# A change to a kernel

A Trainium2 kernel in raw Bass. Each change is traced through the code before it is run; then its result is given, and at the end why.

## The inputs

From the reference program:

~~~python
D_MODEL = 1024
BATCH = 1
SEQ = 256
DEPTH = 2
HEAD_DIM = 64
GROUP_HEADS = 4
GROUP_WIDTH = GROUP_HEADS * HEAD_DIM
N_GROUPS = 4
MIX_WIDTH = N_GROUPS * GROUP_WIDTH
ROPE_THETA = 10000.0
EPS = 1e-6
Q_BLOCK = 128
NEG = -1e30
MLA_Q_RANK = 192
MLA_KV_RANK = 128
MLA_NOPE = 64
MLA_ROPE = 32
MLA_V = 64
MLA_QK = MLA_NOPE + MLA_ROPE
SWA_KV_HEADS = 2
WINDOW = 128
MOBA_BLOCK = 256
MOBA_TOPK = 3
D_FF = 2816
CONV_WIDTH = 3
PLE_DIM = 256
SB_COLS = 3 * GROUP_WIDTH
MLA_COLS = MLA_Q_RANK + MLA_KV_RANK + MLA_ROPE
SWA_COLS = GROUP_WIDTH + 2 * SWA_KV_HEADS * HEAD_DIM
MOBA_COLS = 3 * GROUP_WIDTH
OFF_SB = 0
OFF_MLA = OFF_SB + SB_COLS
OFF_SWA = OFF_MLA + MLA_COLS
OFF_MOBA = OFF_SWA + SWA_COLS
N_IN = OFF_MOBA + MOBA_COLS
kernel_name = 'hybrid_parallel_head_groups_block'
_drawn_inputs = setup_inputs
def setup_inputs(seed: int = 0) -> dict:
    key = jax.random.key(seed)
    ks = jax.random.split(key, 32)
    f32 = jnp.float32
    def nrm(k, shape, fan_in):
        return jax.random.normal(k, shape, f32) * (fan_in ** -0.5)
    def gain(k, shape):
        return 1.0 + 0.05 * jax.random.normal(k, shape, f32)
    L = DEPTH
    return {
        'x': jax.random.normal(ks[0], (BATCH, SEQ, D_MODEL), f32),
        'p': jax.random.normal(ks[1], (DEPTH, BATCH, SEQ, PLE_DIM), f32),
        'positions': jnp.tile(jnp.arange(SEQ, dtype=jnp.int32)[None, :], (BATCH, 1)),
        'attn_norm': gain(ks[2], (L, D_MODEL)),
        'w_in': nrm(ks[3], (L, D_MODEL, N_IN), D_MODEL),
        'mla_q_norm': gain(ks[4], (L, MLA_Q_RANK)),
        'mla_w_uq': nrm(ks[5], (L, MLA_Q_RANK, GROUP_HEADS * MLA_QK), MLA_Q_RANK),
        'mla_kv_norm': gain(ks[6], (L, MLA_KV_RANK)),
        'mla_w_ukv': nrm(ks[7], (L, MLA_KV_RANK, GROUP_HEADS * (MLA_NOPE + MLA_V)), MLA_KV_RANK),
        'mla_q_gain': gain(ks[8], (L, MLA_QK)),
        'mla_k_gain': gain(ks[9], (L, MLA_QK)),
        'swa_q_gain': gain(ks[10], (L, HEAD_DIM)),
        'swa_k_gain': gain(ks[11], (L, HEAD_DIM)),
        'swa_sinks': 0.5 * jax.random.normal(ks[12], (L, GROUP_HEADS), f32),
        'moba_q_gain': gain(ks[13], (L, HEAD_DIM)),
        'moba_k_gain': gain(ks[14], (L, HEAD_DIM)),
        'group_norm': gain(ks[15], (L, MIX_WIDTH)),
        'w_o': nrm(ks[16], (L, MIX_WIDTH, D_MODEL), MIX_WIDTH * 2 * DEPTH),
        'ffn_norm': gain(ks[17], (L, D_MODEL)),
        'w_up': nrm(ks[18], (L, D_MODEL, 2 * D_FF), D_MODEL),
        'conv_w': nrm(ks[19], (L, CONV_WIDTH, 2 * D_FF), CONV_WIDTH),
        'conv_b': 0.01 * jax.random.normal(ks[20], (L, 2 * D_FF), f32),
        'w_down': nrm(ks[21], (L, D_FF, D_MODEL), D_FF * 2 * DEPTH),
        'ple_proj': nrm(ks[22], (L, PLE_DIM, D_MODEL), PLE_DIM * 2 * DEPTH),
        'ple_gate': nrm(ks[23], (L, D_MODEL, D_MODEL), D_MODEL),
    }
def setup_inputs(seed=0):
    import zlib
    import numpy as np
    out = dict(_drawn_inputs(seed))
    spreads = {}
    factors = {'mla_q_norm': 4.667,
     'mla_q_gain': 4.278,
     'mla_k_gain': 4.526,
     'swa_q_gain': 4.066,
     'swa_k_gain': 4.485,
     'swa_sinks': 64.0,
     'moba_q_gain': 4.8,
     'moba_k_gain': 4.567,
     'conv_b': 8.0}
    for name, (base, spread) in spreads.items():
        noise = np.random.default_rng([zlib.crc32(name.encode()), seed]).standard_normal(out[name].shape)
        drawn = base * np.exp(spread * noise) if base else spread * noise
        out[name] = __import__('jax').numpy.asarray(drawn.astype(out[name].dtype))
    for name, factor in factors.items():
        out[name] = (out[name] * factor).astype(out[name].dtype)
    return out
~~~

## The kernel

This version passes the check below. Parts that the changes do not touch are left out, as marked.

~~~python
from contextlib import ExitStack
import numpy as np
import concourse.bass as bass
from concourse import mybir
F32 = mybir.dt.float32
F32R = mybir.dt.float32r
BF16 = mybir.dt.bfloat16
I32 = mybir.dt.int32
ALU = mybir.AluOpType
ACT = mybir.ActivationFunctionType
AX = mybir.AxisListType
P = 128
# ... lines 13 to 27 left out
FT = DFF // P
# ... lines 29 to 44 left out
DEEP = 6
# ... lines 46 to 54 left out
GATE_ROWS = [(0, 2), (2, 2), (4, 2), (6, 1), (7, 1)]
U_WO = len(WIN_PARTS)
U_PROJ = U_WO + len(WO_ROWS)
U_FFN = U_PROJ + 1
U_POOL = U_FFN + 2
STEPS = FT // 2
SEVEN = (4, 6, 8)
FEW = len(SEVEN)
DVE_FROM = 3
def eights(s):
    return s - sum(f < s for f in SEVEN)
def unit_up(s, half):
    return U_FFN + 2 * s + half
WHOLE = (M_MLA_A, M_MLA_B, U_PROJ)
HIGHS, LOWS = [0], [0]
for _u in range(U_POOL):
    HIGHS.append(HIGHS[-1] + (_u not in WHOLE and _u != M_SWA_B))
    LOWS.append(LOWS[-1] + (_u not in WHOLE and _u != U_WO))
U_DOWN = U_FFN + 2 * STEPS
U_GATE = U_DOWN + STEPS
UNITS = U_GATE + len(GATE_ROWS)
EARLY = 2
assert UNITS % DEEP == 0
MAGIC = 1.5 * 2.0 ** 23
TWO_PI = [6.28125, 0.0019353071693331003, 1.0253691153482577e-11]
SLOT = 2048
UP_AT = 32
COLS = ([n * w for _, w, _, n in WIN_PARTS] + [n * D for _, n in WO_ROWS]
        + [SLOT] * (U_GATE - U_PROJ) + [n * D for _, n in GATE_ROWS])
assert len(COLS) == UNITS and max(COLS) == SLOT
_at = [0]
def _cols(n):
    _at[0] += n
    return _at[0] - n
ST_X = _cols(8)
ST_L = _cols(8)
ST_PE = _cols(2)
ST_M = _cols(32)
ST_B = _cols(32)
ST_S = _cols(24)
RS_MLA, RS_MOBA, RS_SWA = _cols(8), _cols(8), _cols(8)
MX = _cols(8)
NB = _cols(8)
SNK = _cols(8)
DENS = [_cols(8) for _ in range(3)]
RDEN = _cols(8)
ST_G = _cols(16)
ST_ALL = _at[0]
GROUP_ORDER = [SB, MLA, MOBA, SWA]
PER_LAYER = {
    "x_squared": 8, "roots": 15, "mean_ready": 2, "up_first": 1, "hn_ready": 4, "xT_ready": 12, "hT_ready": 4, "roots_wide": 1, "row_root": 1,
    "xT_high": 12, "xT_low": 12, "pr_ready": 6, "squared": 7, "sums_ready": 4, "ssk_ready": 1,
    "lat_done": 2, "lat_T": 2, "cT_ready": 2, "mla_up": 2, "mla_up_ready": 4, "v_ready": 6,
    "mla_qk": 2, "mla_T": 2, "mT_ready": 4, "rrow_ready": 1, "up_high": 2, "up_low": 2, "cT_low": 2, "proj_high": 2, "proj_low": 2, "mla_high": 1, "mla_low": 1, "mla_a_high": 1, "mla_a_low": 1, "sbq_high": 1, "sbq_low": 1, "moba_qk": 1,
    "moba_T": 2, "mobaT_ready": 6, "swa_qk": 1, "swa_T": 2, "swaT_ready": 6, "sbT_ready": 3,
    "scores_ready": 9, "upper_rows": 3, "softmax_bias": 9, "sink_arg": 3,
    "sink_exp": 1, "probs_ready": 24, "probs_T": 9, "pt_ready": 7, "pv_ready": 4, "o_copied": 4, "o_T": 4, "pt_last": 2,
    "out_low": 1, "group_out": 3, "group_sq": 8, "group_done": 4, "sb_z": 3, "sb_abs": 3, "sb_exp": 3,
    "sb_log": 3, "sb_soft": 3, "sp_high": 3, "sp_low": 3, "sb_minus": 3, "sb_probs": 3, "groups_T": 4, "mix_ready": 4, "mix_low": 4,
# ... lines 114 to 120 stand in the diff
}
PAIRED = (0, 2, 1, 3)
GROUPED = (0, 1, 2, 3)
EVEN_ODD = ((slice(0, HD), slice(0, H, 2)), (slice(HD, P), slice(1, H, 2)))
LOW_HIGH = ((slice(0, HD), slice(0, 2)), (slice(HD, P), slice(2, H)))
PART_BANKS = (5, 4, 6)
PART_COLS = (slice(512, 1024), slice(0, 512), slice(1024, 1536))
PARTS = 3
AT_START, AT_MIDDLE, AT_GATE = (4, 5, 6, 7), (0, 1, 2, 3), (4, 5, 6, 7)
PROJ_BANKS = (4, 6, 5, 7)
def part_heads(order, part):
    if part == 1:
        return slice(0, H)
    heads = order[part:part + 2]
    return slice(H + heads[0], H + heads[1] + 1, heads[1] - heads[0])
def build(nc, x_in, p_cols, positions, w_in, w_uq, w_ukv, attn_cols, norm_gains,
          small_gains, w_o, w_up, conv_cols, w_down, ple_proj, ple_gate, out):
    with ExitStack() as ctx:
        def sb(name, shape, dt=F32):
            return ctx.enter_context(nc.sbuf_tensor(name, shape, dt))
        def sem(name):
            return ctx.enter_context(nc.semaphore(name))
        with nc.sbuf_tensor("raw", [P, DEEP, SLOT], F32) as raw:
            pass
        wl = sb("wl", [P, DEEP, SLOT], F32R)
        wh0 = sb("wh0", [P, SLOT + UP_AT], F32R)
        rope_c = sb("rope_c", [P, TT, HD])
        ident_b = sb("ident_b", [P, P], BF16)
        inv_freq = sb("inv_freq", [P, HD // 2])
        wh1 = sb("wh1", [P, SLOT + UP_AT], F32R)
        rope_s = sb("rope_s", [P, TT, HD])
        causal = sb("causal", [P, P], BF16)
        gcol = sb("gcol", [P, DEPTH, KT])
        neg_half = sb("neg_half", [P, 16])
        wh2 = sb("wh2", [P, SLOT + UP_AT], F32R)
        neg_tri = sb("neg_tri", [P, P])
        above = sb("above", [P, P], BF16)
        sb("wh_edge", [P, 32])
        wh = (wh0, wh1, wh2)
        x = sb("x", [P, TT, D])
        with nc.sbuf_tensor("proj_h", [P, SLOT], F32R) as proj_h:
            pass
        hT = sb("hT", [P, KT, SEQ])
        with nc.sbuf_tensor("quarters", [P, 2, 1536], F32) as quarters:
# ... lines 165 to 170 left out
        with nc.sbuf_tensor("g_plain", [P, 2 * STEPS, 512], F32) as g_plain:
# ... lines 172 to 174 left out
        with nc.sbuf_tensor("g_late", [P, 2, STEPS - EARLY, 2, SEQ], F32R) as g_late:
# ... lines 176 to 178 left out
        with nc.sbuf_tensor("mT_r", [P, 2 * H * SEQ], F32R) as mT_r:
# ... lines 180 to 187 left out
        with nc.sbuf_tensor("pT_l", [P, 2, SEQ], F32R) as pT_l:
# ... lines 189 to 191 left out
        with nc.sbuf_tensor("a_high", [P, 2, 7 * P], F32R) as a_high:
            pass
        ng = sb("ng", [P, 2 * D])
        with nc.sbuf_tensor("uq_l", [P, 2, H * QK], F32R) as uq_l:
            pass
        uq = sb("uq", [P, 2, H * QK])
        with nc.sbuf_tensor("ukv_l", [P, H * 2 * HD], F32R) as ukv_l:
# ... lines 199 to 205 left out
        with nc.sbuf_tensor("pb_r", [P, 1536], F32R) as pb_r:
            pass
        pb = sb("pb", [P, 1536])
        with nc.sbuf_tensor("pt_r", [P, 1536], F32R) as pt_r:
# ... lines 210 to 234 left out
        def w_high(u):
            a = UP_AT if U_FFN <= u < U_DOWN else 0
            return wh[u % RING][:, a:a + SLOT]
# ... lines 238 to 245 left out
        def g_flat(s, first):
            n = 2 * EARLY + s - EARLY
            return g_plain[:, n if first else n + STEPS - EARLY]
# ... lines 249 to 253 left out
                                 for a in range(2))
        def mixed(high, g):
            return (gT_h if high else gT_l)[:, 0] if g == GROUP_ORDER[0] else (
                hT_h if high else hT_l)[:, 2 * g:2 * g + 2, :]
        cv = [pb[:, 0:1024].rearrange("p (a n) -> p a n", a=4),
              pt[:, 0:1024].rearrange("p (a n) -> p a n", a=4)]
        low_halves = [a[:, H:H + 2, :] for a in (qk_sb, qk_moba)]
        tmp2 = tmp[:].rearrange("p (t n) -> p t n", t=TT)
        raw_landed = [sem(f"raw_landed{n}") for n in range(DEEP)]
        h_made = sem("h_made")
        l_made = sem("l_made")
        ffn_l_made = sem("ffn_l_made")
        w_used = sem("w_used")
        x_landed = [sem(f"x_landed{t}") for t in range(TT)]
        pos_landed = sem("pos_landed")
        gcol_landed = sem("gcol_landed")
        out_landed = sem("out_landed")
        consts_made = sem("consts_made")
        signs_made = sem("signs_made")
        rope_arg, rope_sin = sem("rope_arg"), sem("rope_sin")
        rope_done = sem("rope_done")
        dve_step, pool_step = sem("dve_step"), sem("pool_step")
        F = {name: sem(name) for name in PER_LAYER}
        block = ctx.enter_context(nc.Block())
        def load_small(eng, layer):
            eng.dma_start(sg[:, 0:S_ALL], small_gains[layer].partition_broadcast(P)
                          ).then_inc(F["sg_landed"], 16)
            eng.dma_start(uq[:, 0, :], w_uq[layer][0:P, :]).then_inc(F["uq_landed"], 16)
            for rows in (slice(0, QR - P), slice(QR - P, P)):
                eng.dma_start(uq[rows, 1, :], w_uq[layer][P:QR, :]).then_inc(F["uq2_landed"], 16)
            eng.dma_start(ukv[:], w_ukv[layer]).then_inc(F["ukv_landed"], 16)
        def before(layer):
            return {name: layer * count for name, count in PER_LAYER.items()}
        def quarter(i):
            t, half = divmod(i, 2)
            return t, slice(half * 512, (half + 1) * 512)
        def stat(a, n=1):
            return st[:, a:a + n]
        def per_head(ap, width):
            return ap.unsqueeze(2).broadcast_to([P, ap.shape[1], width])
        def unit_done(eng, layer, u):
            eng.wait_ge(w_used, layer * UNITS + u + 1 + RING)
        def highs(layer, u):
            n = len(WHOLE) + 1
# ... lines 298 to 306 stand in the diff
                sp.dma_start(x[:, t, :], x_in[0, t * P:(t + 1) * P, :]).then_inc(x_landed[t], 16)
            for layer in range(DEPTH):
                base = before(layer)
                def load(src, u):
                    slot, k = u % DEEP, src.shape[1]
                    if layer or u >= DEEP:
                        sp.wait_ge(w_used, layer * UNITS + u - DEEP + 1 + RING)
                    sp.dma_start(raw[:, slot, 0:COLS[u]].rearrange("p (k n) -> p k n", k=k),
                                 src).then_inc(raw_landed[slot], 16)
                def rows(w, k, n):
                    return w[layer][k * P:(k + n) * P, :].rearrange("(k p) n -> p k n", p=P)
                def load_up(s, half):
                    w = w_up[layer].rearrange("(k p) n -> p k n", p=P)
                    c = s * 256 + half * DFF
                    load(w[:, :, c:c + 256], unit_up(s, half))
                for u, (c, w, k, n) in enumerate(WIN_PARTS):
                    load(rows(w_in, k, n)[:, :, c:c + w], u)
                    if layer == 0 and u == M_SB_K:
                        load_small(sp, 0)
                for n, (k, m) in enumerate(WO_ROWS):
                    load(rows(w_o, k, m), U_WO + n)
                load(rows(ple_proj, 0, 2), U_PROJ)
                for s in range(STEPS):
                    for half in range(2):
                        load_up(s, half)
                    if s == 2 and layer + 1 < DEPTH:
                        load_small(sp, layer + 1)
                for s in range(STEPS):
                    load(rows(w_down, 2 * s, 2), U_DOWN + s)
                for n, (k, m) in enumerate(GATE_ROWS):
                    load(rows(ple_gate, k, m), U_GATE + n)
            for i in range(4):
                t, c = quarter(i)
                sp.wait_ge(F["x_done"], 4 * (DEPTH - 1) + i + 1)
                sp.dma_start(out[0, t * P:(t + 1) * P, c], x[:, t, c]).then_inc(out_landed, 16)
            sp.wait_ge(out_landed, 16 * 4)
        @block.gpsimd
        def _(pool):
            for t, v in ((neg_half, -0.5), (ident, 0.0), (causal, 0.0), (above, 0.0),
                         (neg_tri, -1.0), (neg_ones, -1.0)):
                pool.memset(t[:], v).then_inc(consts_made, 1)
            for j in range(HD // 2):
                freq = float(np.float32(ROPE_THETA ** (-2.0 * j / HD)))
# ... lines 350 to 370 left out
            for layer in range(DEPTH):
                base = before(layer)
                def low(u, done=ffn_l_made):
                    slot, n = u % DEEP, COLS[u]
                    pool.wait_ge(h_made, highs(layer, u))
                    pool.tensor_tensor(wl[:, slot, 0:n], raw[:, slot, 0:n],
                                       w_high(u)[:, 0:n].bitcast(F32), ALU.subtract
# ... lines 378 to 417 left out
                def rope_angles():
# ... lines 419 to 428 left out
                    for length in TWO_PI:
                        chained(ts(part, turns, length, None, ALU.mult))
                        chained(tt(angle, angle, part, ALU.subtract))
# ... lines 432 to 434 left out
                    chained(tt(part, tmp[:, 0:64], part, ALU.subtract))
# ... lines 436 to 443 left out
                        pool.tensor_copy(rope_c32[:, :, a * 16:(a + 1) * 16],
                                         rope_c[:, :, 0:32:2])
                        last = pool.tensor_copy(rope_s32[:, :, a * 16:(a + 1) * 16],
                                                rope_s[:, :, a * 32:(a + 1) * 32:2])
                    last.then_inc(rope_done, 1)
                if layer == 0:
                    rope_angles()
                def make_tables():
                    for i, c in enumerate((S_SWAQ, S_SWAK, S_MOBAQ, S_MOBAK)):
                        def gain(a, n):
                            return sg[:, a:a + n].unsqueeze(1).broadcast_to([P, TT, n])
                        for o, table, g in (
                                (gc[:, i], rope_c[:], gain(c, HD)),
                                (gs[:, i, :, 0:32], rope_s[:, :, 0:32], gain(c + 32, 32)),
                                (gs[:, i, :, 32:64], rope_s[:, :, 32:64], gain(c, 32))):
                            last = pool.tensor_tensor(o, table, g, ALU.mult)
                    last.then_inc(F["tables"], 1)
                pool.wait_ge(F["sums_ready"], base["sums_ready"] + 1)
                mean(ST_L, 2, QR)
                chained(mean(ST_L + 2, 2, KVR))
                inverse_root(ST_L, 4).then_inc(F["roots"], 1)
                if layer == 0:
                    rope_tables()
                pool.wait_ge(F["sums_ready"], base["sums_ready"] + 2)
                ssk = stat(ST_M + 8, 8).rearrange("p (t h) -> p t h", t=TT)
                chained(pool.tensor_tensor(ssk, ssk, stat(ST_PE, 2).unsqueeze(2)
                                           .broadcast_to([P, TT, H]), ALU.add))
                chained(mean(ST_M, 16, QK))
                pool.tensor_tensor(stat(ST_M + 24, 8), stat(ST_M + 8, 8), neg_half[:, 0:8],
                                   ALU.pow).then_inc(F["roots"], 1)
                chained(pool.tensor_tensor(stat(ST_M + 16, 8), stat(ST_M, 8), neg_half[:, 0:8],
                                           ALU.pow))
                query_scale(RS_MLA, stat(ST_M + 16, 8).rearrange("p (t h) -> p t h", t=TT), QK)
                if layer == 0:
                    pool.wait_ge(l_made, lows(layer, M_SWA_B))
                    pool.wait_ge(F["sg_landed"], base["sg_landed"] + 16)
                    pool.wait_ge(rope_done, 1)
                    make_tables()
                heads_root(ST_B, H, RS_MOBA, 3)
                low(U_WO, F["out_low"])
                heads_root(ST_S, 2, RS_SWA, 4, group=0)
                for n in range(1, 4):
                    group_root(n)
# ... lines 487 to 493 stand in the diff
                if layer + 1 < DEPTH:
                    pool.wait_ge(F["sg_landed"], 16 * (layer + 2))
                    make_tables()
        @block.scalar
        def _(act):
            act.dma_start(gcol[:], attn_cols).then_inc(gcol_landed, 16)
            def x_square(i):
                t, c = quarter(i)
                return act.activation(hn[:, t, c], x[:, t, c], ACT.Square, scale=D ** -0.5,
                                      accum_out=stat(ST_X + i))
            for layer in range(DEPTH):
                base = before(layer)
                def high(u, halves=None):
                    slot, n, c = u % DEEP, COLS[u], 0
                    act.wait_ge(raw_landed[slot],
                                (layer * (UNITS // DEEP) + u // DEEP + 1) * 16)
                    last = u - RING
                    while last in WHOLE:
                        last -= RING
                    act.wait_ge(w_used, layer * UNITS + last + 1 + RING)
                    if halves:
                        c = n // 2
                        act.activation(w_high(u)[:, 0:c], raw[:, slot, 0:c], ACT.Copy
                                       ).then_inc(F[halves], 1)
                    act.activation(w_high(u)[:, c:n], raw[:, slot, c:n], ACT.Copy
                                   ).then_inc(h_made, 1)
                def x_high(n, banks, quarters=range(4)):
                    for k in quarters:
                        t, half = divmod(k, 2)
                        c = slice(4 * half, 4 * half + 4), slice(t * P, (t + 1) * P)
                        if n == 0:
                            act.wait_ge(F["hT_ready"], base["hT_ready"] + k + 1)
                            src = hT[:, c[0], c[1]]
                        else:
                            act.wait_ge(F["xT_ready"], base["xT_ready"] + n + k + 1)
                            src = ps[:, banks[k], :].rearrange("p (k n) -> p k n", k=4)
                        act.activation((hU_h if n == 4 else hT_h)[:, c[0], c[1]], src, ACT.Copy
                                       ).then_inc(F["xT_high"], 1)
                def latent_high(a, unit, layer, name):
                    n = COLS[unit]
                    act.wait_ge(raw_landed[unit], (layer * (UNITS // DEEP) + 1) * 16)
                    act.activation(a[:, 0:n], raw[:, unit, 0:n], ACT.Copy).then_inc(F[name], 1)
                def copied(dst, src, ready, n, done, **kw):
# ... lines 537 to 724 left out
                act.wait_ge(raw_landed[U_PROJ % DEEP],
                            (layer * (UNITS // DEEP) + U_PROJ // DEEP + 1) * 16)
                act.activation(proj_h[:], raw[:, U_PROJ % DEEP, :], ACT.Copy
# ... lines 728 to 752 left out
                def low_half(s, half):
                    bank = 4 * (1 - s % 2) + 2 * half
                    unit_done(act, layer, unit_up(s, half))
# ... lines 756 to 773 left out
                def seven_high(i):
                    u = U_DOWN + SEVEN[i]
                    if i > 1:
                        unit_done(act, layer, U_DOWN + SEVEN[i - 2])
# ... lines 778 to 782 left out
                    if i == 1:
                        act.wait_ge(F["prod"], base["prod"] + STEPS - 1)
                        act.wait_ge(F["g_low"], base["g_low"] + eights(STEPS - 1))
# ... lines 786 to 790 left out
                for s in range(STEPS):
                    low_half(s, 0)
                    high(unit_up(s, 0) + 3)
# ... lines 794 to 797 left out
                    elif s > 1:
# ... lines 799 to 801 left out
                    high(unit_up(s, 1) + 3)
                    silu(s)
                    taps(s, 1)
                product_high(STEPS - 1)
                for s in range(DVE_FROM, STEPS):
                    if s in SEVEN:
                        act.wait_ge(F["w_sums"], base["w_sums"] + 4 * SEVEN.index(s) + 2)
                    high(U_DOWN + s)
                    if s in SEVEN:
                        seven_high(SEVEN.index(s))
                act.wait_ge(F["sevens_done"], base["sevens_done"] + 1)
                for o, bank in ((both_sums, 6), (minus_both, 5)):
                    act.activation(o, ps[:, bank, :], ACT.Copy).then_inc(F["sevens_copied"], 1)
                high(U_GATE)
                high(U_GATE + 1)
                x_high(8, AT_GATE)
                for n in range(2, len(GATE_ROWS)):
                    high(U_GATE + n)
                if layer + 1 < DEPTH:
                    act.wait_ge(F["g_low"], base["g_low"] + STEPS - FEW)
                    latent_high(pt_r, M_MLA_B, layer + 1, "mla_high")
                    latent_high(pb_r, M_MLA_A, layer + 1, "mla_a_high")
                for b in range(4):
                    t, c = quarter(b)
                    if b < 3:
                        act.wait_ge(F["gate_ready"], base["gate_ready"] + b + 1)
                    else:
                        unit_done(act, layer, UNITS - 1)
                    act.activation(hn[:, t, c], ps[:, b, :], ACT.Sigmoid
                                   ).then_inc(F["sigmoid"], 1)
                    if layer + 1 < DEPTH and b:
                        act.wait_ge(F["x_done"], base["x_done"] + b)
                        x_square(b - 1).then_inc(F["x_squared"], 1)
        @block.tensor
        def _(pe):
            pe.sem_inc(w_used, RING)
            pe.wait_ge(consts_made, 6)
            for _ in range(6):
                pe.matmul(ps[:, 7, 0:P], neg_ones[:], neg_ones[:], start=True, stop=True,
                          skip_group_check=True)
            pe.wait_ge(consts_made, 12)
            for layer in range(DEPTH):
                base = before(layer)
                def unit(u):
                    if u in WHOLE:
                        pe.wait_ge(raw_landed[u % DEEP],
                                   (layer * (UNITS // DEEP) + u // DEEP + 1) * 16)
                    elif u == U_WO:
# ... lines 850 to 855 stand in the diff
                    else:
                        pe.wait_ge(ffn_l_made, ffn_lows(layer, u))
                    return u % DEEP, w_high(u)
                def split_product(dst, a_h, a_l, b_h, b_l, start, stop):
                    pe.matmul(dst, a_h, b_h, start=start, stop=False, skip_group_check=True)
                    pe.matmul(dst, a_h, b_l, start=False, stop=False, skip_group_check=True)
                    return pe.matmul(dst, a_l, b_h, start=False, stop=stop,
                                     skip_group_check=True)
                def project_tile(u, t, banks, col, quarters=None, part=None):
                    (slot, high), (_, w, k0, n) = unit(u), WIN_PARTS[u]
                    if quarters is not None:
                        pe.wait_ge(F["hT_ready"], base["hT_ready"] + 2 * t + quarters + 1)
                    for i in part or range(n):
                        k, c, tok = k0 + i, slice(i * w, (i + 1) * w), slice(t * P, (t + 1) * P)
                        o = ps[:, banks[t], col:col + w]
                        if u in WHOLE:
                            mm = pe.matmul(o, hT[:, k, tok], raw[:, slot, c], start=k == 0,
                                           stop=k == KT - 1, skip_group_check=True)
                        else:
                            mm = split_product(o, hT_h[:, k, tok], hT_l[:, k, tok],
                                               high[:, c], wl[:, slot, c], k == 0,
                                               k == KT - 1)
                    if t == TT - 1 and i == n - 1:
                        mm.then_inc(w_used, 1)
                def project(u, banks, col):
                    for t in range(TT):
                        project_tile(u, t, banks, col)
                def project_T(u, bank, columns=range(2), blocks=range(KT), halves=False):
                    slot, high = (u % DEEP, w_high(u)) if halves else unit(u)
                    for j in columns:
                        for k in blocks:
                            c = slice(k * 256 + j * P, k * 256 + (j + 1) * P)
                            mm = split_product(ps[:, bank, j * 256:(j + 1) * 256],
                                               high[:, c], wl[:, slot, c], hT_h[:, k, :],
                                               hT_l[:, k, :], j == 0 and k == 0, k == KT - 1)
                    if j == 1 and k == KT - 1:
                        mm.then_inc(w_used, 1)
                def x_T(src, banks, ready, quarters=range(4)):
                    for k in quarters:
                        t, half = divmod(k, 2)
                        if ready:
                            pe.wait_ge(F[ready[0]], base[ready[0]] + ready[1] + k + 1)
                        elif layer:
# ... lines 899 to 906 left out
                def wide(u, n, k0, act_h, act_l, first, last, name=None):
                    slot, high = unit(u)
                    for b in range(4):
                        t, half = divmod(b, 2)
                        tok = slice(t * P, (t + 1) * P)
                        for k in range(n):
                            c = slice(k * D + half * 512, k * D + half * 512 + 512)
                            mm = split_product(ps[:, b, :],
                                               act_h[:, k0 + k, tok], act_l[:, k0 + k, tok],
                                               high[:, c], wl[:, slot, c],
# ... lines 917 to 1016 left out
                def latent_B(t, lows):
# ... lines 1018 to 1021 left out
                    for i in range(KT // 2):
# ... lines 1023 to 1027 left out
                        else:
                            pe.matmul(o, hT_h[:, k, tok], pt_r[:, c], start=False, stop=False,
                                      skip_group_check=True)
                            pe.matmul(o, hT_h[:, k, tok], wl[:, M_MLA_B, c], start=False,
# ... lines 1032 to 1087 left out
                pe.wait_ge(F["up_low"], base["up_low"] + 2)
# ... lines 1089 to 1186 left out
                def project_out(n, banks=range(4), blocks=None):
# ... lines 1188 to 1190 left out
                    for b in banks:
                        t, half = divmod(b, 2)
                        tok = slice(t * P, (t + 1) * P)
                        for k in blocks or range(m):
                            c = slice(k * D + half * 512, k * D + half * 512 + 512)
                            mm = split_product(ps[:, b, :], act_h[:, k0 % 2 + k, tok],
                                               act_l[:, k0 % 2 + k, tok], high[:, c],
                                               wl[:, slot, c], n == 0 and k == 0,
# ... lines 1199 to 1203 left out
                def project_last():
                    u = U_WO + len(WO_ROWS) - 1
                    (k0, m), g = WO_ROWS[-1], WO_ROWS[-1][0] // 2
                    slot, high = u % DEEP, w_high(u)
# ... lines 1208 to 1216 left out
                    pe.wait_ge(h_made, highs(layer, u))
# ... lines 1218 to 1220 left out
                    passes(mixed(True, g), wl[:, slot])
# ... lines 1222 to 1286 left out
                def project_p(n, blocks=range(2)):
                    slot, _ = unit(U_PROJ)
                    t, half = divmod(n, 2)
                    for k in blocks:
                        c = slice(k * D + half * 512, k * D + half * 512 + 512)
                        tok = slice(t * P, (t + 1) * P)
                        mm = split_product(ps[:, PROJ_BANKS[n], :], pT_h[:, k, tok],
                                           pT_l[:, k, tok], proj_h[:, c], wl[:, slot, c],
# ... lines 1295 to 1310 left out
                def up(s, half):
                    slot, high = unit(unit_up(s, half))
                    if half == 0 and s > 1:
                        pe.wait_ge(F["conv_done"], base["conv_done"] + (s - 1) * 4)
                    for j in range(2):
                        if s == 0:
                            n = PROJ_BANKS.index(4 + 2 * half + j)
# ... lines 1318 to 1322 left out
                        if s == 0 and half == 0 and j == 0:
                            pe.wait_ge(F["xT_low"], base["xT_low"] + 5)
                            for k, c in enumerate(cols):
# ... lines 1326 to 1329 left out
                                pe.matmul(o, wl[:, slot, c], hU_h[:, k, :], start=False,
# ... lines 1331 to 1337 left out
                        for k, c in enumerate(cols):
                            pe.matmul(both, high[:, c], hU_all[:, k].rearrange("p a n -> p (a n)"), start=k == 0,
                                      stop=False, skip_group_check=True)
                            mm = pe.matmul(o, wl[:, slot, c], hU_h[:, k, :], start=False,
                                           stop=k == KT - 1, skip_group_check=True)
                    mm.then_inc(w_used, 1)
                for s in range(STEPS):
                    for half in range(2):
                        up(s, half)
                pe.wait_ge(F["conv_done"], base["conv_done"] + 4 * (STEPS - 1))
                def down_seven(i):
                    s = SEVEN[i]
                    slot, high = unit(U_DOWN + s)
# ... lines 1351 to 1362 left out
                    if i == 0:
                        pe.wait_ge(F["conv_done"], base["conv_done"] + 4 * STEPS)
                    low = wl[:, slot]
# ... lines 1366 to 1373 left out
                    if i == FEW - 1:
                        mm.then_inc(F["sevens_done"], 1)
                    product(1, a22, high, low, 2).then_inc(w_used, 1)
                for s in range(STEPS):
                    if s in SEVEN:
                        down_seven(SEVEN.index(s))
                        continue
                    pe.wait_ge(F["g_low"], base["g_low"] + eights(s + 1))
                    wide(U_DOWN + s, 2, 0, g_high(s), g_low(s), s == 0, s == STEPS - 1,
                         name="down_done" if s == STEPS - 1 else None)
                x_T(x, AT_GATE, ("x_mlp", 0))
                slot, high = unit(U_GATE)
                for t in range(TT):
                    tok = slice(t * P, (t + 1) * P)
                    pe.wait_ge(F["xT_high"], base["xT_high"] + 8 + 2 * t + 1)
                    for half in range(2):
                        o = ps[:, 2 * t + half, :]
                        for k in range(GATE_ROWS[0][1]):
# ... lines 1392 to 1394 left out
                            pe.matmul(o, hT_h[:, k, tok], wl[:, slot, c], start=False,
# ... lines 1396 to 1404 left out
                wide(U_GATE + 1, GATE_ROWS[1][1], GATE_ROWS[1][0], hT_h, hT_l, False, False)
                def gate(n, t, half):
                    (k0, m), (slot, high), b = GATE_ROWS[n], unit(U_GATE + n), 2 * t + half
                    tok = slice(t * P, (t + 1) * P)
                    for k in range(m):
                        c = slice(k * D + half * 512, k * D + half * 512 + 512)
                        mm = split_product(ps[:, b, :], hT_h[:, k0 + k, tok],
                                           hT_l[:, k0 + k, tok], high[:, c],
                                           wl[:, slot, c], False, k0 + k == KT - 1)
# ... lines 1414 to 1429 left out
        def _(dve):
# ... lines 1431 to 1445 left out
            for layer in range(DEPTH):
# ... lines 1447 to 1460 left out
                def x_low(n, banks, quarters=range(4)):
                    for k in quarters:
# ... lines 1463 to 1468 left out
                        tt(l[o], src, h[o].bitcast(F32), ALU.subtract
                           ).then_inc(F["xT_low"], 1)
                def latent_low(o, a, unit, n, high, low):
                    dve.wait_ge(F[high], n)
                    c = slice(0, COLS[unit])
                    tt(o[:, c], raw[:, unit, c], a[:, c].bitcast(F32), ALU.subtract
# ... lines 1475 to 1499 left out
                def low(u, halves=False):
                    slot, n, c = u % DEEP, COLS[u], 0
                    if halves:
                        c = n // 2
                        dve.wait_ge(F["sbq_high"], base["sbq_high"] + 1)
                        tt(wl[:, slot, 0:c], raw[:, slot, 0:c], w_high(u)[:, 0:c].bitcast(F32),
                           ALU.subtract).then_inc(F["sbq_low"], 1)
                    dve.wait_ge(h_made, highs(layer, u))
                    tt(wl[:, slot, c:n], raw[:, slot, c:n], w_high(u)[:, c:n].bitcast(F32),
                       ALU.subtract).then_inc(l_made, 1)
                def split_unit(u):
                    slot, n = u % DEEP, COLS[u]
                    dve.wait_ge(raw_landed[slot],
                                (layer * (UNITS // DEEP) + u // DEEP + 1) * 16)
                    unit_done(dve, layer, u - RING)
                    high = w_high(u)[:, 0:n]
                    chained(dve.tensor_copy(high, raw[:, slot, 0:n]))
                    tt(wl[:, slot, 0:n], raw[:, slot, 0:n], high.bitcast(F32), ALU.subtract
                       ).then_inc(l_made, 1)
                def low_part(u, part):
                    slot, n = u % DEEP, COLS[u] // 2
                    c = slice(part * n, (part + 1) * n)
                    if part:
                        dve.wait_ge(h_made, highs(layer, u))
                    else:
                        dve.wait_ge(F["up_first"], base["up_first"] + 1)
                    last = tt(wl[:, slot, c], raw[:, slot, c], w_high(u)[:, c].bitcast(F32),
                              ALU.subtract)
                    if part:
                        last.then_inc(l_made, 1)
                def group_low(n):
                    g = GROUP_ORDER[n]
                    dve.wait_ge(F["mix_ready"], base["mix_ready"] + n + 1)
                    tt(mixed(False, g), ps[:, 7, :].rearrange("p (k n) -> p k n", k=2),
                       mixed(True, g).bitcast(F32), ALU.subtract).then_inc(F["mix_low"], 1)
# ... lines 1535 to 1549 left out
                def row_max(g, rs, order=PAIRED, sinks=None):
                    if g:
                        dve.wait_ge(F["probs_ready"], base["probs_ready"] + 8 * g)
                    for part in range(PARTS):
# ... lines 1554 to 1571 left out
                        tt(col(SNK), sink, col(MX), ALU.subtract).then_inc(F["sink_arg"], 1)
# ... lines 1573 to 1601 left out
                if layer == 0:
# ... lines 1603 to 1606 left out
                    latent_low(wl[:, M_MLA_B], pt_r, M_MLA_B, 1, "mla_high", "mla_low")
# ... lines 1608 to 1665 left out
                for o, w, h in ((uq_l, uq, uq_h), (ukv_l, ukv, ukv_h)):
                    tt(o[:], w[:], h[:].bitcast(F32), ALU.subtract).then_inc(F["up_low"], 1)
                for t in range(TT):
# ... lines 1669 to 1671 left out
                    tt(cT_l[:, 0:3:2, tok], src[:, 0:3:2], cT_h[:, 0:3:2, tok].bitcast(F32),
                       ALU.subtract)
                    o = cT_h[QR - P:P, 1, tok]
                    tt(o, src[QR - P:P, 1], o.bitcast(F32), ALU.subtract).then_inc(F["cT_low"], 1)
# ... lines 1676 to 1725 left out
                for b in range(3):
                    c = slice(b * 512, (b + 1) * 512)
                    dve.wait_ge(F["sp_high"], base["sp_high"] + b + 1)
                    tt(pt_r[:, c], sb_sp[:, c], sp_h[b].bitcast(F32), ALU.subtract
# ... lines 1730 to 1762 left out
                tt(wl[:, U_PROJ % DEEP, :], raw[:, U_PROJ % DEEP, :], proj_h[:].bitcast(F32),
                   ALU.subtract).then_inc(F["proj_low"], 1)
# ... lines 1765 to 1772 left out
                low(14)
                group_low(3)
                def add_to_x(name, unit, done, quarters=range(4)):
                    for b in quarters:
                        t, c = quarter(b)
                        if b < 3:
                            dve.wait_ge(F[name], base[name] + b + 1)
                        else:
                            unit_done(dve, layer, unit)
                        tt(x[:, t, c], x[:, t, c], ps[:, b, :], ALU.add).then_inc(F[done], 1)
                low_part(U_FFN, 0)
                add_to_x("wo_done", U_PROJ - 1, "x_mid", (0, 1))
                tt(pT_l[:], pT[:], pT_h[:].bitcast(F32), ALU.subtract).then_inc(F["proj_low"], 1)
                add_to_x("wo_done", U_PROJ - 1, "x_mid", (2,))
                x_mean(0)
                add_to_x("wo_done", U_PROJ - 1, "x_mid", (3,))
                norm(1)
                low_part(U_FFN, 1)
                x_low(4, AT_MIDDLE)
                low(U_FFN + 1)
                def summed(s, half):
                    bank = 4 * (1 - s % 2) + 2 * half
                    dve.wait_ge(F["low_copied"], base["low_copied"] + 2 * s + half + 1)
                    o = ps[:, bank:bank + 2, 0:SEQ]
                    tt(o, o, low_halves[half], ALU.add).then_inc(F["halves_summed"], 1)
                    dve.wait_ge(F["halves_summed"], base["halves_summed"] + 2 * s + half + 1)
                def taps(s, half):
                    par, bank = s % 2, 4 * (1 - s % 2) + 2 * half
                    for tap, name, before in ((1, "tap1", "tap2"), (0, "conv_done", "tap1")):
                        d = 2 - tap
                        for j in range(2):
                            i = 2 * half + j
                            f = s * 2 + half * FT + j
                            o = cv[par][:, i, d:SEQ]
                            dve.wait_ge(F[before], base[before] + s * 4 + i + 1)
                            stt(o, ps[:, bank + j, 0:SEQ - d], conv[:, tap, f:f + 1], o,
                                ALU.mult, ALU.add).then_inc(F[name], 1)
                def product(s):
                    g = cv[s % 2][:, 0:2, :]
                    dve.wait_ge(F["silu"], base["silu"] + s + 1)
                    dve.wait_ge(F["conv_done"], base["conv_done"] + s * 4 + 4)
                    o = g_flat(s, True).rearrange("p (k n) -> p k n", k=2) if s in SEVEN else g
                    tt(o, g, cv[s % 2][:, 2:4, :], ALU.mult).then_inc(F["prod"], 1)
                def product_low(s):
# ... lines 1817 to 1829 stand in the diff
                def weight_sums(i):
                    u = U_DOWN + SEVEN[i]
                    slot = u % DEEP
                    dve.wait_ge(raw_landed[slot],
                                (layer * (UNITS // DEEP) + u // DEEP + 1) * 16)
                    unit_done(dve, layer, U_DOWN + SEVEN[i - 2] if i > 1 else U_DOWN - 1)
                    b12, b11, b22, b21 = (raw[:, slot, n * 512:(n + 1) * 512] for n in range(4))
                    t2, t3, t4 = (quarters[:, i % 2, n * 512:(n + 1) * 512]
                                  for n in range(3))
                    tt(t3, b12, b22, ALU.add).then_inc(F["w_sums"], 1)
                    for n, (o, one, two) in enumerate(((b12, b12, b11), (t2, b12, b22),
                                                       (t4, t2, b21))):
                        tt(o, one, two, ALU.add).then_inc(F["w_sums"], 1)
                        if n < 2:
                            dve.wait_ge(F["w_sums"], base["w_sums"] + 4 * i + n + 2)
                def act_sums(i):
                    dve.wait_ge(F["prod"], base["prod"] + SEVEN[i] + 1)
                    a21, a11, a22, a12 = (g_flat(SEVEN[i], True)[:, n * P:(n + 1) * P]
                                          for n in range(4))
                    s1, s2, s3, s4 = (g_flat(SEVEN[i], False)[:, n * P:(n + 1) * P]
                                      for n in range(4))
                    chained(tt(s1, a21, a22, ALU.subtract))
                    tt(s3, a11, a21, ALU.subtract)
                    chained(tt(s2, s1, a11, ALU.subtract))
                    tt(s4, a12, s2, ALU.add).then_inc(F["a_sums"], 1)
                def act_rest(i):
                    dve.wait_ge(F["a_rounded"], base["a_rounded"] + i + 1)
                    rounded = a_high[:, i % 2].bitcast(F32)
                    s = SEVEN[i]
                    raw_a, sums_a = (g(s).rearrange("p k n -> p (k n)") for g in (g_high, g_low))
                    tt(raw_a[:, P:4 * P], g_flat(s, True)[:, P:4 * P], rounded[:, 0:3 * P],
                       ALU.subtract)
                    tt(sums_a, g_flat(s, False), rounded[:, 3 * P:7 * P], ALU.subtract
                       ).then_inc(F["a_rest"], 1)
                def weight_rest(i):
                    dve.wait_ge(F["w_rounded"], base["w_rounded"] + i + 1)
                    o = quarter_sums(i)
                    tt(o, quarters[:, i % 2], quarter_highs(i).bitcast(F32), ALU.subtract
                       ).then_inc(F["w_rest"], 1)
                def down_low(s):
                    u = U_DOWN + s
                    slot = u % DEEP
                    dve.wait_ge(h_made, highs(layer, u))
                    tt(wl[:, slot], raw[:, slot], w_high(u).bitcast(F32), ALU.subtract
                       ).then_inc(F["down_low"], 1)
                for s in range(DVE_FROM, STEPS):
                    if s in SEVEN:
                        weight_sums(SEVEN.index(s))
                        act_sums(SEVEN.index(s))
                    down_low(s)
                    if s in SEVEN:
                        act_rest(SEVEN.index(s))
                        weight_rest(SEVEN.index(s))
                dve.wait_ge(F["sevens_copied"], base["sevens_copied"] + 2)
                parts = [x[:, t, c] for t, c in map(quarter, range(4))]
                chained(tt(both_sums, both_sums, ps[:, 4, :], ALU.add))
                chained(tt(minus_both, minus_both, both_sums, ALU.subtract))
# ... lines 1887 to 1889 left out
                chained(tt(minus_both, minus_both, ps[:, 7, :], ALU.subtract))
                tt(parts[0], parts[0], minus_both, ALU.add).then_inc(F["sevens_added"], 1)
                chained(tt(parts[3], parts[3], ps[:, 4, :], ALU.add))
                add_to_x("down_done", U_GATE - 1, "x_mlp")
                x_low(8, AT_GATE)
                if layer + 1 < DEPTH:
                    latent_low(wl[:, M_MLA_B], pt_r, M_MLA_B, layer + 2, "mla_high", "mla_low")
# ... lines 1897 to 1935 left out
~~~

## The check

Each version is built for the chip and then run in the instruction-level simulator with its race detector on. The run must end, and the outputs must be finite and agree with the reference within bounds. A version can fail by a data race, a semaphore race, a deadlock, NaN or inf, wrong values, a read of memory that it has not written, or a refusal by the build. The simulator fills memory that was never written with NaN and refuses most reads of bytes that still belong to an earlier tile.

## Change 1, to the kernel above

~~~diff
--- before.py
+++ after.py
@@ -114,7 +114,7 @@
     "wo_done": 3, "x_mid": 4, "low_copied": 2 * STEPS, "halves_summed": 2 * STEPS, "tap2": 4 * STEPS, "tap1": 4 * STEPS, "conv_done": 4 * STEPS,
     "silu": STEPS, "prod": STEPS, "g_high": STEPS - FEW, "g_low": STEPS - FEW,
     "w_sums": 4 * FEW, "a_sums": FEW, "a_rounded": FEW, "a_rest": FEW, "w_rounded": FEW, "w_rest": FEW,
-    "down_low": STEPS - DVE_FROM, "sevens_done": 1, "sevens_copied": 2, "sevens_added": 1,
+    "down_low": STEPS - DVE_FROM, "ffn_up_low": 2 * STEPS - 3, "sevens_done": 1, "sevens_copied": 2, "sevens_added": 1,
     "proj_done": 3, "pp_ready": 4, "down_done": 3, "x_mlp": 4, "gate_ready": 3, "sigmoid": 4, "ple_term": 4,
     "x_done": 4, "tables": 1, "sg_landed": 16, "uq_landed": 16, "uq2_landed": 32,
     "ukv_landed": 16, "conv_landed": 16, "p_landed": 16, "ng_landed": 16,
@@ -298,9 +298,11 @@
             return layer * (UNITS - n) + (u + 1 - n if u >= U_FFN else HIGHS[u + 1])
         def lows(layer, u):
             return layer * LOWS[U_POOL] + LOWS[u + 1]
+        BY_VECTOR = [unit_up(s, n) for s in range(1, STEPS) for n in range(2)][1:]
+        POOL_UNITS = [u for u in (*range(U_POOL, U_DOWN + DVE_FROM), *range(U_GATE, UNITS))
+                      if u not in BY_VECTOR]
         def ffn_lows(layer, u):
-            n = STEPS - DVE_FROM
-            return layer * (UNITS - U_POOL - n) + (u + 1 - U_POOL - (n if u >= U_GATE else 0))
+            return layer * len(POOL_UNITS) + POOL_UNITS.index(u) + 1
         @block.sync
         def _(sp):
             for t in range(TT):
@@ -487,7 +489,7 @@
                 for t in range(TT):
                     x_root(1, t)
                 pool.wait_ge(F["hn_ready"], base["hn_ready"] + 4)
-                for u in (*range(U_POOL, U_DOWN + DVE_FROM), *range(U_GATE, UNITS)):
+                for u in POOL_UNITS:
                     if u == U_GATE:
                         pool.wait_ge(F["sevens_added"], base["sevens_added"] + 1)
                     low(u)
@@ -850,6 +852,8 @@
                         pe.wait_ge(F["out_low"], layer + 1)
                     elif u < U_POOL:
                         pe.wait_ge(l_made, lows(layer, u))
+                    elif u in BY_VECTOR:
+                        pe.wait_ge(F["ffn_up_low"], base["ffn_up_low"] + BY_VECTOR.index(u) + 1)
                     elif U_DOWN + DVE_FROM <= u < U_GATE:
                         pe.wait_ge(F["down_low"],
                                    base["down_low"] + u + 1 - U_DOWN - DVE_FROM)
@@ -1817,13 +1821,22 @@
                     dve.wait_ge(F["g_high"], base["g_high"] + eights(s + 1))
                     tt(g_low(s), cv[s % 2][:, 0:2, :], g_high(s).bitcast(F32), ALU.subtract
                        ).then_inc(F["g_low"], 1)
+                def up_low(u):
+                    slot = u % DEEP
+                    dve.wait_ge(h_made, highs(layer, u))
+                    tt(wl[:, slot], raw[:, slot], w_high(u).bitcast(F32), ALU.subtract
+                       ).then_inc(F["ffn_up_low"], 1)
                 dve.wait_ge(F["conv_landed"], base["conv_landed"] + 16)
                 for s in range(STEPS):
                     summed(s, 0)
+                    if s + 1 < STEPS:
+                        up_low(unit_up(s + 1, 1))
                     if s and s - 1 not in SEVEN:
                         product_low(s - 1)
                     taps(s, 0)
                     summed(s, 1)
+                    if s + 2 < STEPS:
+                        up_low(unit_up(s + 2, 0))
                     taps(s, 1)
                     product(s)
                 product_low(STEPS - 1)
~~~

### Trace

1. Hunks in order:
   - `PER_LAYER` gains semaphore `ffn_up_low`, count `2 * STEPS - 3`.
   - `BY_VECTOR` and `POOL_UNITS` are new lists; `ffn_lows` now counts by `POOL_UNITS.index(u)`, touching waits on `ffn_l_made`.
   - The Pool loop runs only over `POOL_UNITS`, writing fewer `wl` slots.
   - `unit` on PE gains a branch waiting on `ffn_up_low`.
   - DVE gains `up_low(u)`, which reads `raw` and `wh` and writes `wl[:, slot]`. It is called after `summed(s, 0)` for `unit_up(s + 1, 1)` and after `summed(s, 1)` for `unit_up(s + 2, 0)`.

2. Numbers. `FT` = 22, so `STEPS` = 11. `UNITS = U_FFN + 22 + 11 + 5` must divide by 6. The call `low(14)` just before `group_low(3)` fits `U_PROJ` = 15 and `U_FFN` = 16, giving `U_POOL` = 18, `U_DOWN` = 38, `U_GATE` = 49, `UNITS` = 54. `RING` is 3 by `wh = (wh0, wh1, wh2)`; its own line is left out.

3. Does the list match the count? `unit_up(s, n)` for s = 1..10 gives 18..37; `[1:]` drops 18, leaving 19..37, which is 19 units. `2 * 11 - 3` = 19. `POOL_UNITS` is 18, 38, 39, 40, 49..53, nine units. Units 41..48 stay with `down_low`. Each unit from 18 on has exactly one maker, and PE's branches select the same partition.

4. Does DVE make them in index order? s=0: 19, 20. s=1: 21, 22. s=5: 29, 30. s=8: 35, 36. s=9: only 37, since 11 < 11 fails. s=10: none. The order is 19..37, and PE waits `base + index + 1`: 1 for unit 19, 19 for unit 37; in layer 1 the base is 19. Only DVE increments this semaphore and nothing clears it, so no other increment can meet the wait.

5. The Pool count: unit 18 waits for 1, 38 for 2, 40 for 4, 49 for 5, 53 for 9, then layer 1 starts from 9. Pool increments in that order. The shown PE use reaches `ffn_lows` only for these units, so `.index` finds each. Any use in left-out lines cannot be checked.

6. Does DVE wait for a high part that ACT makes too late? ACT in step s runs `low_half(s, 0)` and immediately `high(unit_up(s, 0) + 3)`. At s=0 that is `high(19)`, needing `w_used` past unit 16, which `low_half(0, 0)` already awaited. DVE reaches `up_low(19)` after `summed(0, 0)`, which needs only `low_copied` from that half. At s=5 the high is 26+3 = 29, exactly `unit_up(6, 1)`. The first call has no cycle.

7. The second call needs `high(unit_up(s, 1) + 3)`: s=0 gives 20, s=5 gives 30, s=8 gives 36. ACT issues it before `silu(s)` and `taps(s, 1)`. Could ACT be stuck first on something DVE does only after this `up_low`? DVE has left only `taps(s, 1)` and `product(s)`. `silu(s)` and ACT's second taps come after that high. Lines 794 to 797 and 799 to 801 are left out; the printed frame places there the work for step s-1's product and the second half copy, whose DVE inputs precede the call. `summed(s, 1)` itself has already received `low_copied` for half 1. No printed line closes a circle.

8. Does PE starve? Up unit 18 needs Pool; 19 needs DVE step 0; for s=2, unit 20 needs DVE step 0 plus `conv_done` of step 0, unit 21 needs DVE step 1's first call. DVE step 1 starts with `low_copied` 3, from PE unit 18 only. Last trip: unit 36 comes from DVE step 8, unit 37 from step 9 after unit 34. In step 9 the first call needs `high(37)`, which needs unit 34 used; PE has used it before `low_half(9, 0)` finishes. Progress holds to the end.

9. Is `wl` overwritten while PE still reads it? Unit 24 takes slot 0, last held by 18. DVE waits `h_made` for 24; ACT's `high(24)` waited until unit 21 was used. The Trainium skill's TensorE page states matmuls complete in program order, so unit 18 is finished. The same chain orders Pool's old write of slot 0 ahead of DVE's. Unit 19 takes slot 1 from 13, with unit 16 already used. In reverse, Pool's unit 38 takes slot 2 from DVE's 32, after 35 is used.

10. Are `raw` and `wh` replaced under DVE's read? The load of u+6 waits for `w_used` of u; `high(u + 3)` waits for the same. PE increments it only after its `ffn_up_low` wait for u, which follows DVE's completed subtraction. Both reads are covered. The producer side is `h_made`: units 18 and 19 in layer 0 need 15 and 16, since `highs` gives u + 1 - 4. ACT awaited `raw_landed` before the high, so DVE sees the DMA's bytes through that chain.

11. DVE neighbours. The VectorE page warns that its drain does not make a same-engine read-after-write safe. `summed` ends in a wait on `halves_summed`; taps wait on `tap2`/`tap1`; `product_low` waits on `g_high`. The inserted subtraction shares no bytes with these and removes no wait.

12. Operands: `wl[:, slot]`, `raw[:, slot]`, `w_high(u)` are all 128 by 2048 in SBUF from partition 0, the form `down_low` uses with the same dtypes. For up units `w_high` starts at column 32 and ends at 2080, the full `wh` width. `COLS` for those units is 2048, so all bytes are written. The names listed in `PER_LAYER` come to 109 and the others shown to about 22, below the 256 on the core, of which some are reserved.

13. Does dropping Pool's waits loosen PSUM? Up step 1 reuses banks 0..3; unit 18 still waits on Pool, and unit 19 now waits on DVE work issued after `x_low(4, AT_MIDDLE)`. Later steps keep `conv_done`. Pool running to unit 38 early still stops at `h_made` for 38, and gate lows still wait for `sevens_added`.

14. The forecast is a pass. The riskiest new access is DVE's write to `wl[:, slot]` in `up_low`, closed by `dve.wait_ge(h_made, highs(layer, u))` through ACT's wait on `w_used`. The remaining doubt lies in ACT's left-out lines between the two highs and in unseen users of `ffn_lows`.

Verdict before the run: it passes the check (chance of passing: 90 in 100).

### Result

The version passed the check. It also gave the right result on a Trainium2 chip.

## Why change 1 passed

A near version failed with a data race:

~~~text
RaceCondition: Single-core race (core 0)
READ(wh1) without proper synchronization with prior op WRITE(wh1) which is Activation instruction #148, but this READ is only synchronized with Activation instructions through #146.
Prior Instruction I-861 : ACT Activation wait:S[w_used]>=20 out=[dt.float32r@wh1_set+32:[[2080, 128], [1, 2048]]] in=[dt.float32@raw_set+2048:[[12288, 128], [1, 2048]], 0, 1, 0] func=ActivationFunctionType.Copy  update:S[h_made]++1
[cut]
~~~

From that version to this one:

~~~diff
--- before.py
+++ after.py
@@ -115,5 +115,5 @@
     "silu": STEPS, "prod": STEPS, "g_high": STEPS - FEW, "g_low": STEPS - FEW,
     "w_sums": 4 * FEW, "a_sums": FEW, "a_rounded": FEW, "a_rest": FEW, "w_rounded": FEW, "w_rest": FEW,
-    "down_low": STEPS - DVE_FROM, "up_low": 2 * STEPS - 3, "sevens_done": 1, "sevens_copied": 2, "sevens_added": 1,
+    "down_low": STEPS - DVE_FROM, "ffn_up_low": 2 * STEPS - 3, "sevens_done": 1, "sevens_copied": 2, "sevens_added": 1,
     "proj_done": 3, "pp_ready": 4, "down_done": 3, "x_mlp": 4, "gate_ready": 3, "sigmoid": 4, "ple_term": 4,
     "x_done": 4, "tables": 1, "sg_landed": 16, "uq_landed": 16, "uq2_landed": 32,
@@ -854,5 +854,5 @@
                         pe.wait_ge(l_made, lows(layer, u))
                     elif u in BY_VECTOR:
-                        pe.wait_ge(F["up_low"], base["up_low"] + BY_VECTOR.index(u) + 1)
+                        pe.wait_ge(F["ffn_up_low"], base["ffn_up_low"] + BY_VECTOR.index(u) + 1)
                     elif U_DOWN + DVE_FROM <= u < U_GATE:
                         pe.wait_ge(F["down_low"],
@@ -1826,5 +1826,5 @@
                     dve.wait_ge(h_made, highs(layer, u))
                     tt(wl[:, slot], raw[:, slot], w_high(u).bitcast(F32), ALU.subtract
-                       ).then_inc(F["up_low"], 1)
+                       ).then_inc(F["ffn_up_low"], 1)
                 dve.wait_ge(F["conv_landed"], base["conv_landed"] + 16)
                 for s in range(STEPS):
~~~

The easiest place to break was the count that PE trusts before it reads a unit. The line `pe.wait_ge(F["ffn_up_low"], base["ffn_up_low"] + BY_VECTOR.index(u) + 1)` is sound because only the new `up_low(u)` increments that semaphore, 19 times a layer in the order 19 to 37. The subtraction itself follows `dve.wait_ge(h_made, highs(layer, u))`.

The near version used the name `up_low`, which `PER_LAYER` already holds with count 2. DVE raises it twice a layer for `uq_l` and `ukv_l`, and PE has passed `pe.wait_ge(F["up_low"], base["up_low"] + 2)` before the up projection. In layer 0 the wait for unit 19 is for 1, so it was already met.

The message fits unit 19: `w_used` >= 20 is 16 + 1 + 3, `raw` offset 2048 is slot 1, and 19 % 3 selects `wh1`. The reader is cut from the message; likely it is PE's matmul on `high[:, c]`. The later dictionary entry would also have made the per-layer base 19 against 21 real increments.

The rule comes from the code: one semaphore carrying two streams cannot stand for either one's count unless the waits and the table count both streams in their order.

The trace in hindsight. The forecast was right. Step 4 decided it: one incrementing site, calls in list order, 19 waits against 19 increments. Steps 9 and 10 close the reuse of `wl`, `raw` and `wh`. Step 12's 109 names and 22 further semaphores recount correctly.

Step 2 inferred `U_FFN` = 16 and `RING` = 3 from unprinted lines; the message's unit 19 values agree with them. Step 7 guessed at ACT's left-out lines, and step 5 left unseen users of `ffn_lows` open. The pass settles both for the simulator, and the chip run also gave the right result. Step 14 named the write to `wl` as the riskiest access, while the near version broke at PE's wait.

To carry over. When a change adds a per-layer semaphore to a name-keyed table, check that the name is new, and that its increments come from one stream whose number and order match the waits and the table's count.
